# A change to a kernel

A Trainium2 kernel in Tile. Each change is traced through the code before it is run; then its result is given, and at the end why.

## The inputs

From the reference program:

~~~python
D_MODEL = 2048
BATCH = 1
SEQ = 256
DEPTH = 2
RMS_EPS = 1e-5
HEAD_DIM = 64
SWA_Q_HEADS = (D_MODEL // 2) // HEAD_DIM
SWA_GQA_RATIO = 4
SWA_KV_HEADS = SWA_Q_HEADS // SWA_GQA_RATIO
SWA_GROUP = SWA_Q_HEADS // SWA_KV_HEADS
WINDOW = 128
BLOCK = 128
MLSTM_HEADS = 4
MLSTM_V_DIM = (D_MODEL // 2) // MLSTM_HEADS
MLSTM_QK_DIM = MLSTM_V_DIM // 2
MLSTM_CHUNK = 128
GATE_SOFTCAP = 15.0
FOX_HEAD_DIM = 128
FOX_HEADS = D_MODEL // FOX_HEAD_DIM
FOX_BLOCK = 128
FFN_HIDDEN = -(-(8 * D_MODEL) // (3 * 256)) * 256
EVEN_SIZES = (SWA_Q_HEADS * HEAD_DIM, SWA_KV_HEADS * HEAD_DIM, SWA_KV_HEADS * HEAD_DIM,
              MLSTM_HEADS * MLSTM_QK_DIM, MLSTM_HEADS * MLSTM_QK_DIM,
              MLSTM_HEADS * MLSTM_V_DIM, MLSTM_HEADS * MLSTM_V_DIM,
              MLSTM_HEADS, MLSTM_HEADS)
EVEN_IN = sum(EVEN_SIZES)
EVEN_MIX = SWA_Q_HEADS * HEAD_DIM + MLSTM_HEADS * MLSTM_V_DIM
FOX_IN = sum(FOX_SIZES)
FOX_MIX = FOX_HEADS * FOX_HEAD_DIM
def setup_inputs(seed: int = 0) -> dict:
    key = jax.random.key(seed)
    ks = jax.random.split(key, 18)
    f32 = jnp.float32
    n_even = (DEPTH + 1) // 2
    n_odd = DEPTH // 2
    nrm = lambda k, shape, s: s * jax.random.normal(k, shape, f32)
    return {
        'x': nrm(ks[0], (BATCH, SEQ, D_MODEL), 1.0),
        'norm_mix': 1.0 + nrm(ks[1], (DEPTH, D_MODEL), 0.02),
        'norm_ffn': 1.0 + nrm(ks[2], (DEPTH, D_MODEL), 0.02),
        'norm_final': 1.0 + nrm(ks[3], (D_MODEL,), 0.02),
        'w_in_even': nrm(ks[4], (n_even, D_MODEL, EVEN_IN), D_MODEL ** -0.5),
        'w_out_even': nrm(ks[5], (n_even, EVEN_MIX, D_MODEL), EVEN_MIX ** -0.5),
        'swa_sinks': nrm(ks[6], (n_even, SWA_Q_HEADS), 0.5),
        'mlstm_b_i': nrm(ks[7], (n_even, MLSTM_HEADS), 0.1),
        'mlstm_b_f': jax.random.uniform(ks[8], (n_even, MLSTM_HEADS), f32, 3.0, 6.0),
        'mlstm_head_gain': 1.0 + nrm(ks[9], (n_even, MLSTM_HEADS * MLSTM_V_DIM), 0.02),
        'w_in_odd': nrm(ks[10], (n_odd, D_MODEL, FOX_IN), D_MODEL ** -0.5),
        'fox_b_f': jax.random.uniform(ks[11], (n_odd, FOX_HEADS), f32, 1.0, 4.0),
        'w_out_odd': nrm(ks[12], (n_odd, FOX_MIX, D_MODEL), FOX_MIX ** -0.5),
        'w_gate': nrm(ks[13], (DEPTH, D_MODEL, FFN_HIDDEN), D_MODEL ** -0.5),
        'w_up': nrm(ks[14], (DEPTH, D_MODEL, FFN_HIDDEN), D_MODEL ** -0.5),
        'w_down': nrm(ks[15], (DEPTH, FFN_HIDDEN, D_MODEL), FFN_HIDDEN ** -0.5),
    }
def setup_inputs(seed=0):
    import zlib
    import numpy as np
    out = dict(_drawn_inputs(seed))
    spreads = {}
    factors = {'norm_ffn': 2.854,
     'norm_final': 8.649,
     'swa_sinks': 2.866,
     'mlstm_b_i': 64.0,
     'mlstm_head_gain': 6.388}
    for name, (base, spread) in spreads.items():
        noise = np.random.default_rng([zlib.crc32(name.encode()), seed]).standard_normal(out[name].shape)
        drawn = base * np.exp(spread * noise) if base else spread * noise
        out[name] = __import__('jax').numpy.asarray(drawn.astype(out[name].dtype))
    for name, factor in factors.items():
        out[name] = (out[name] * factor).astype(out[name].dtype)
    return out
~~~

## The kernel

This version passes the check below. Parts that the changes do not touch are left out, as marked.

~~~python
from contextlib import ExitStack
import concourse.bass as bass
import concourse.tile as tile
from concourse import mybir
from concourse._compat import with_exitstack
F32 = mybir.dt.float32
BF16 = mybir.dt.bfloat16
F32R = mybir.dt.float32r
U16 = mybir.dt.uint16
AF = mybir.ActivationFunctionType
ALU = mybir.AluOpType
AX = mybir.AxisListType.X
PSUM = bass.MemoryType.PSUM
DRAM = bass.MemoryType.DRAM
P = 128
D = 2048
S = 256
NT = S // P
KT = D // P
FF = 5632
NB = 512
CK = 2
EPS = 1e-5
NEG = -1.0e30
SWA_H, HD, KVH = 16, 64, 4
ML_H, QK, VD = 4, 128, 256
FOX_H, FD = 16, 128
OFF_QS, OFF_KS = 0, 1024
OFF_QM, OFF_KM, OFF_VM, OFF_OM = 1536, 2048, 2560, 3584
CAP = 15.0
FILL = 24
ORDER = ((0, 0), (1, 1), (0, 2), (1, 3), (0, 4), (1, 5), (0, 6), (0, 7))
DOWN = {
    6: ((0, 0), (1, 1), (0, 2), (1, 3), (0, 4), (0, 5)),
    8: ((0, 0), (1, 1), (0, 2), (1, 3), (0, 4), (1, 5), (0, 6), (0, 7)),
}
MID = 6
MID_DOWN = 5
AHEAD = (5, 6)
MIX = ((0, 0), (1, 1), (0, 2), (1, 3), (0, 4), (1, 5), (0, 6), (0, 7))
NX = 3
W_RAWS = 4
LATER = (6, 10, 3, 5)
LATER_DOWN = (5, 6)
RAWS = 4
PARTS = (0, 3, 7, 11)
def mixed_of(order):
    return [p for w, p in order if w]
@with_exitstack
def trunk(
# ... lines 51 to 69 left out
):
    nc = tc.nc
    sp_ = ctx.enter_context(tc.tile_pool(name="split", bufs=1))
    xh = sp_.tile([P, KT, S], F32R, name="xh")
    xl = sp_.tile([P, KT, S], F32R, name="xl")
    mh = sp_.tile([P, KT, S], F32R, name="mh")
    ml = sp_.tile([P, KT, S], F32R, name="ml")
    wp = ctx.enter_context(tc.tile_pool(name="wp", bufs=6))
    wr = ctx.enter_context(tc.tile_pool(name="wr", bufs=4))
    cp = ctx.enter_context(tc.tile_pool(name="cp", bufs=1))
    sm = ctx.enter_context(tc.tile_pool(name="sm", bufs=2))
    fill = ctx.enter_context(tc.tile_pool(name="fill", bufs=1)).tile([P, FILL], F32, name="fill")
    nc.gpsimd.memset(fill[:, 0:8], 0.0)
    pa = ctx.enter_context(tc.tile_pool(name="pa", bufs=4, space=PSUM))
    pm = ctx.enter_context(tc.tile_pool(name="pm", bufs=4, space=PSUM))
    dp = ctx.enter_context(tc.tile_pool(name="dp", bufs=1, space=DRAM))
    warm = cp.tile([P, 1], F32, name="warm")
# ... lines 87 to 89 left out
    gp = early.enter_context(tc.tile_pool(name="gp", bufs=1))
    gn = [gp.tile([2 * KT, P], F32, name=f"gn{i}") for i in range(2)]
    nc.scalar.dma_start(gn[0], norm_mix.rearrange("l (k p) -> (l k) p", p=P))
    def load_raw(w, k0, c0, n, pool=wr, bufs=4):
        raw = pool.tile([P, CK, NB], F32, tag="raw", name="raw", bufs=bufs)
        nc.sync.dma_start(
            raw[:, :, 0:n], w[k0 * P : (k0 + CK) * P, c0 : c0 + n].rearrange("(k p) n -> p k n", p=P)
        )
        return raw
    wi = w_in_even[0]
    h = cp.tile([P, NT, D], F32, name="h")
# ... lines 101 to 106 left out
    ident = cp.tile([P, P], F32, name="ident")
# ... lines 108 to 111 left out
    ones = cp.tile([P, P], F32, name="ones")
    nc.gpsimd.memset(ones, 1.0)
    upper = cp.tile([P, P], F32, name="upper")
# ... lines 115 to 117 left out
    mhalf = cp.tile([P, 8], F32, name="mhalf")
    nc.gpsimd.memset(mhalf, -0.5)
    nc.gpsimd.dma_start(gn[1], norm_ffn.rearrange("l (k p) -> (l k) p", p=P))
    bias_g = cp.tile([P, 8], F32, name="bias_g")
    nc.gpsimd.dma_start(bias_g[:, 0:4], mlstm_b_i[0].partition_broadcast(P))
    nc.gpsimd.dma_start(bias_g[:, 4:8], mlstm_b_f[0].partition_broadcast(P))
    sink = cp.tile([P, SWA_H], F32, name="sink")
    nc.gpsimd.dma_start(sink, swa_sinks[0].partition_broadcast(P))
    bias_f = cp.tile([P, FOX_H], F32, name="bias_f")
    nc.gpsimd.dma_start(bias_f, fox_b_f[0].partition_broadcast(P))
    gT = cp.tile([P, 4 * KT], F32, name="gT")
    def gain_columns(i):
        pg = pm.tile([P, NB], F32, tag="pm", name="pg")
        nc.tensor.transpose(pg[:, 0 : 2 * KT], gn[i], ident[0 : 2 * KT, 0 : 2 * KT])
        nc.vector.tensor_copy(gT[:, 2 * i * KT : 2 * (i + 1) * KT], pg[:, 0 : 2 * KT])
    gain_columns(0)
    latest = [None]
    def load_chunk(w, k0, c0, n):
        raw = ahead.pop(0) if ahead else load_raw(w, k0, c0, n)
        return split_chunk(raw, n)
    def split_chunk(raw, n):
        hi = wp.tile([P, CK, NB], F32R, tag="hi", name="hi")
        lo = wp.tile([P, CK, NB], F32R, tag="lo", name="lo")
        latest[0] = nc.scalar.copy(hi[:, :, 0:n], raw[:, :, 0:n])
        nc.vector.tensor_tensor(
            out=lo[:, :, 0:n], in0=raw[:, :, 0:n], in1=hi[:, :, 0:n].bitcast(F32), op=ALU.subtract
        )
        return hi, lo
    def new_acc():
        return [pa.tile([P, NB], F32, tag="acc", name="acc") for _ in range(NT)]
    later = []
    def run_due(todo, step):
        while todo and todo[0][0] <= step:
            with tc.issue_after(latest[0].ins):
                todo.pop(0)[1]()
    def gemm(acc, lhs, w, c0, n, k_from, k_to, k_all, skew=1, step=0):
        k0 = k_from
        while k0 < k_to:
# ... lines 156 to 170 left out
            k0 += len(chunks) * CK
    def x_of(k):
        return xh[:, k, :], xl[:, k, :]
    def m_of(k):
        return mh[:, k, :], ml[:, k, :]
    def project(w, c0, n):
        acc = new_acc()
        gemm(acc, x_of, w, c0, n, 0, KT, KT)
        return acc
    sums = {}
    def square_sum(key, n):
        if n == 0:
            sums[key] = sm.tile([P, NT, 4], F32, tag="ss", name="ss")
        for t in range(NT):
            junk = sm.tile([P, NB], BF16, tag="junk", name="junk", bufs=1)
            nc.scalar.activation(
                junk, h[:, t, n * NB : (n + 1) * NB], AF.Square, accum_out=sums[key][:, t, n : n + 1]
            )
    def rstd(key):
        tot = sm.tile([P, NT], F32, tag="tot", name="tot")
        nc.vector.reduce_sum(tot, sums[key], axis=AX)
        nc.vector.tensor_scalar(tot, tot, 1.0 / D, EPS, op0=ALU.mult, op1=ALU.add)
        r = sm.tile([P, NT], F32, tag="r", name="r")
        nc.gpsimd.tensor_tensor(out=r, in0=tot, in1=mhalf[:, 0:NT], op=ALU.pow)
        return r
    def whole(hi, lo, pair):
        ks = slice(2 * pair, 2 * pair + 2)
        return lambda full: nc.vector.tensor_tensor(
            out=full, in0=hi[:, ks, :].bitcast(F32), in1=lo[:, ks, :].bitcast(F32), op=ALU.add
        )
    def sums_of(pool, sh, sl, copies, full=None, tags=("tmp", "tmp")):
        if full is None:
            full = pool.tile([P, 2, NT, P], F32, tag=tags[0], name="full")
            copies(full.rearrange("p i t q -> p i (t q)"))
        s = pool.tile([P, 4, P], F32, tag=tags[1], name="s4")
        nc.vector.tensor_tensor(out=s[:, 0, :], in0=full[:, 0, 1, :], in1=full[:, 1, 1, :], op=ALU.add)
        nc.vector.tensor_tensor(out=s[:, 1, :], in0=s[:, 0, :], in1=full[:, 0, 0, :], op=ALU.subtract)
        nc.vector.tensor_tensor(out=s[:, 2, :], in0=full[:, 0, 0, :], in1=full[:, 0, 1, :], op=ALU.subtract)
        nc.vector.tensor_tensor(out=s[:, 3, :], in0=full[:, 1, 0, :], in1=s[:, 1, :], op=ALU.subtract)
        split_plain(sh, sl, s)
    def split_scaled(idx, n, extra=None, joined=None):
        for half in range(2):
            if joined is None:
                pt = pm.tile([P, 2, NT, P], F32, tag="pm", name="pt")
# ... lines 215 to 229 left out
            if extra is not None and pair in mixed_of(ORDER):
                sh, sl, pool = extra
                j = mixed_of(ORDER).index(pair)
                def copies(full):
                    for i in range(2):
                        g = gT[:, idx * KT + 2 * pair + i : idx * KT + 2 * pair + i + 1]
                        nc.scalar.mul(full[:, i, :], pt[:, i, :, :].rearrange("p t q -> p (t q)"), g)
                sums_of(pool, sh[:, j, :, :], sl[:, j, :, :], copies)
    def split_turned(idx, n, flat, turned, extra=None):
        planes = flat.bitcast(U16).rearrange("p (b t n) -> p b t n", b=2, t=NT)
        hu = h[:, :, n * NB : (n + 1) * NB].bitcast(U16).rearrange("p t (n b) -> p t n b", b=2)
        for b in range(2):
            nc.scalar.copy(planes[:, b, :, :], hu[:, :, :, b])
            for t in range(NT):
                nc.sync.dma_start_transpose(turned[:, b, :, t, :], planes[:, b, t, :])
        def join():
            ju = flat.bitcast(U16).rearrange("p (n b) -> p n b", b=2)
            for b in range(2):
                nc.scalar.copy(ju[:, :, b], turned[:, b, :, :, :].rearrange("p k t q -> p (k t q)"))
            split_scaled(idx, n, extra, flat.rearrange("p (k s) -> p k s", k=4))
        return join
    def scrap(fp, n):
        if n % 2 == 0:
            box = fp.tile([P, 4, NB], F32, tag="c", name="box", bufs=1)
            halves = box[:, 0:2, :], box[:, 2:4, :]
        elif n == 3:
            halves = [fp.tile([P, 3, NB], F32, tag=f"sd{i}", name="box", bufs=1)[:, 0:CK, :] for i in range(2)]
        else:
            halves = [fp.tile([P, CK, NB], F32, tag="raw", name="box", bufs=RAWS) for _ in range(2)]
        flat, turned = (a.rearrange("p a n -> p (a n)") for a in halves)
        return flat, turned.bitcast(U16).rearrange("p (b k t q) -> p b k t q", b=2, t=NT, q=P)
    def split_plain(dst_h, dst_l, src):
        nc.scalar.copy(dst_h, src)
        nc.vector.tensor_tensor(out=dst_l, in0=src, in1=dst_h.bitcast(F32), op=ALU.subtract)
    def add_out(acc, n):
        for t in range(NT):
            o = h[:, t, n * NB : (n + 1) * NB]
            nc.vector.tensor_tensor(out=o, in0=acc[t], in1=o, op=ALU.add)
    def transpose_many(dst, srcs):
        m = len(srcs)
        pt = pm.tile([P, 4, P], F32, tag="pm", name="ptm")
        for i, s_ in enumerate(srcs):
            nc.tensor.transpose(pt[:, i, :], s_, ident)
        nc.vector.tensor_copy(dst, pt[:, 0:m, :])
    def attention(sp, q_of, k_of, v_of, dv, scale, bias0, bias1, k_tile, sinks=None, negc=None, s_bufs=2):
        s = sp.tile([P, 4, 3 * P], F32, tag="s", name="s", bufs=s_bufs)
        for b, cols, bias in ((0, P, bias0), (1, S, bias1)):
            pq = [pm.tile([P, 2, cols], F32, tag="pm", name=f"p{b}") for _ in range(2)]
            for j in range(4):
                nc.tensor.matmul(pq[j % 2][:, j // 2, :], q_of(j, b), k_of(j)[:, 0:cols], start=True, stop=True)
            for half in range(2):
                hs = slice(half, 4, 2)
                nc.vector.scalar_tensor_tensor(
                    out=s[:, hs, b * P : b * P + cols],
                    in0=pq[half],
                    scalar=scale,
                    in1=bias[:, hs, :],
                    op0=ALU.mult,
                    op1=ALU.add,
                )
        parts = (slice(0, P), slice(P, 3 * P))
        mx = sm.tile([P, NT, 4], F32, tag="mx", name="mx")
        for b in range(NT):
            nc.vector.reduce_max(mx[:, b, :], s[:, :, parts[b]], axis=AX)
        neg = sm.tile([P, NT, 4], F32, tag="neg", name="neg")
        den = sm.tile([P, NT, 4], F32, tag="den", name="den")
        if sinks is not None:
            sk = sinks[:, None, :].broadcast_to([P, NT, 4])
            nc.vector.tensor_tensor(out=mx, in0=mx, in1=sk, op=ALU.max)
            nc.vector.tensor_scalar(neg, mx, -1.0, None, op0=ALU.mult)
        else:
            nc.vector.tensor_tensor(out=mx, in0=mx, in1=negc, op=ALU.subtract)
            nc.vector.scalar_tensor_tensor(
                out=neg, in0=negc, scalar=-1.0, in1=mx, op0=ALU.mult, op1=ALU.subtract
            )
        for b in range(NT):
# ... lines 306 to 310 left out
        if sinks is not None:
            es = sm.tile([P, NT, 4], F32, tag="es", name="es")
            nc.vector.tensor_tensor(out=es, in0=neg, in1=sk, op=ALU.add)
            nc.scalar.activation(es, es, AF.Exp)
            nc.vector.tensor_tensor(out=den, in0=den, in1=es, op=ALU.add)
        rec = sm.tile([P, NT, 4], F32, tag="rec", name="rec")
        nc.vector.reciprocal(rec, den)
# ... lines 318 to 321 left out
        def rest():
            t0 = sp.tile([P, 4, S], F32, tag="t0", name="t0", bufs=1)
            t1 = sp.tile([P, 4, P], F32, tag="t1", name="t1", bufs=1)
            for half in range(2):
                pt = pm.tile([P, 2, S], F32, tag="pm", name="pp")
                for jj in range(2):
                    j = 2 * half + jj
                    for b in range(NT):
                        nc.tensor.transpose(pt[:, jj, b * P : (b + 1) * P], s[:, j, b * P : (b + 1) * P], ident)
                nc.scalar.copy(t0[:, 2 * half : 2 * half + 2, :], pt)
            pt = pm.tile([P, 4, P], F32, tag="pm", name="pp1")
            for j in range(4):
                nc.tensor.transpose(pt[:, j, :], s[:, j, 2 * P : 3 * P], ident)
            nc.vector.tensor_copy(t1, pt)
            def pv(po, j):
                nc.tensor.matmul(po, v_of(j, 0), t0[:, j, :], start=True, stop=False)
                nc.tensor.matmul(po[:, P : 2 * P], v_of(j, 1), t1[:, j, :], start=False, stop=True)
            per = P // dv
            for q in range(0, 4 // per, 2):
                po = pm.tile([P, 2, S], F32, tag="pm", name="po")
                for i in range(2):
                    for u in range(per):
                        pv(po[u * dv : (u + 1) * dv, i, :], (q + i) * per + u)
                ks = slice(k_tile + q, k_tile + q + 2)
                split_plain(mh[:, ks, :], ml[:, ks, :], po)
        return rest
    def spare_halves():
        return [
            tuple(
                m[:, 8 + 4 * a : 12 + 4 * a, :].rearrange("p k s -> p (k s)").rearrange("p (c n) -> p c n", c=2)
                for m in (mh, ml)
            )
            for a in range(2)
        ]
    def out_proj(w, idx, key, extra):
        last, rest = KT - 4, []
        for n0 in (0, 2):
            accs = [new_acc() for _ in range(2)]
            for i in range(2):
                gemm(accs[i], m_of, w, (n0 + i) * NB, NB, 0, last, KT, step=6 * i)
            for i in range(2):
                gemm(accs[i], m_of, w, (n0 + i) * NB, NB, last, KT, KT, step=6)
                add_out(accs[i], n0 + i)
                (later if n0 == 0 else rest).append(
                    (LATER[n0 + i], split_turned(idx, n0 + i, *scrap(extra[2], n0 + i), extra))
                )
                square_sum(key, n0 + i)
        return rest
    def three(o, ah, al, hi, lo, start, stop):
        nc.tensor.matmul(o, ah, hi, start=start, stop=False)
        nc.tensor.matmul(o, ah, lo, start=False, stop=False)
        nc.tensor.matmul(o, al, hi, start=False, stop=stop)
    def bank(par, name):
        return pm.tile([P, NB], F32, tag="pm", name=name) if par else pa.tile([P, NB], F32, tag="acc", name=name)
    def pair_group(fp, par, lhs, sums, mats, order, todo=(), halves=None):
        plain = [[bank(par, "acc") for _ in range(NT)] for _ in range(2)]
        todo = list(todo)
        prods = None
        kinds = [kind for kind, _ in order]
        t0, t1 = slice(0, P), slice(P, 2 * P)
        for pos, (kind, pair) in enumerate(order):
            k0 = 2 * pair
            if not kind:
                last = pos == len(order) - 1
                walk = [(i, t) for i in range(CK) for t in range(NT)]
                if last:
                    walk.sort(key=lambda it: it[1])
                for m, (w, c0) in enumerate(mats):
                    hi, lo = load_chunk(w, k0, c0, NB)
                    run_due(todo, pos)
                    for i, t in walk:
                        ah, al = lhs(k0 + i)
                        ts = slice(t * P, (t + 1) * P)
                        three(
                            plain[m][t], ah[:, ts], al[:, ts], hi[:, i, :], lo[:, i, :],
                            pos == 0 and i == 0, last and i == CK - 1,
                        )
                continue
            first, last = 1 not in kinds[:pos], 1 not in kinds[pos + 1 :]
            if first:
                prods = [bank(1 - par, "prod") for _ in range(4)]
            ra, rb = (load_raw(w, k0, c0, NB, fp, W_RAWS if halves else RAWS) for w, c0 in mats)
            hg, lg = split_chunk(ra, NB)
            run_due(todo, pos)
            t4 = ra if halves else fp.tile([P, 2, NB], F32, tag="t4", name="t4", bufs=1)
            ta, tb, tc_, td = (
                (ra[:, 0, :], rb[:, 0, :], rb[:, 1, :], ra[:, 1, :])
                if halves
                else (t4[:, 0, :], t4[:, 1, :], ra[:, 0, :], ra[:, 1, :])
            )
            hu = wp.tile([P, CK, NB], F32R, tag="hi", name="hi")
            lu = wp.tile([P, CK, NB], F32R, tag="lo", name="lo")
# ... lines 414 to 419 left out
            for src in (ra, rb) if halves else (t4, ra):
                if halves:
                    hs, ls = halves.pop(0)
                    halves.append((hs, ls))
                else:
                    hs = fp.tile([P, 2, NB], F32R, tag="ht", name="ht")
                    ls = fp.tile([P, 2, NB], F32R, tag="lt", name="lt")
                split_plain(hs, ls, src)
                parts.append((hs, ls))
            where = ((0, 0), (1, 0), (1, 1), (0, 1)) if halves else ((0, 0), (0, 1), (1, 0), (1, 1))
            ht = [parts[a][0][:, b, :] for a, b in where]
            lt = [parts[a][1][:, b, :] for a, b in where]
            sh, sl = sums(pair)
            xa, la = lhs(k0)
            xb, lb = lhs(k0 + 1)
            three(prods[0], xa[:, t0], la[:, t0], hg[:, 0, :], lg[:, 0, :], first, last)
            three(plain[0][0], xb[:, t0], lb[:, t0], hg[:, 1, :], lg[:, 1, :], False, False)
            three(plain[1][0], sh[:, 3, :], sl[:, 3, :], hu[:, 1, :], lu[:, 1, :], False, False)
            three(prods[1], sh[:, 0, :], sl[:, 0, :], ht[0], lt[0], first, last)
            three(prods[2], sh[:, 2, :], sl[:, 2, :], ht[1], lt[1], first, last)
            three(prods[3], sh[:, 1, :], sl[:, 1, :], ht[2], lt[2], first, last)
            three(plain[0][1], xb[:, t1], lb[:, t1], ht[3], lt[3], False, False)
        c = fp.tile([P, 4, NB], F32, tag="c", name="c", bufs=1)
        nc.scalar.copy(c[:, 0, :], prods[0])
        nc.vector.tensor_tensor(out=c[:, 2, :], in0=prods[3], in1=c[:, 0, :], op=ALU.add)
        nc.vector.tensor_tensor(out=c[:, 1, :], in0=prods[2], in1=c[:, 2, :], op=ALU.add)
        nc.vector.tensor_tensor(out=c[:, 3, :], in0=prods[1], in1=c[:, 1, :], op=ALU.add)
        nc.vector.tensor_tensor(out=c[:, 2, :], in0=prods[1], in1=c[:, 2, :], op=ALU.add)
        return plain, c
    def ffn(layer, fp, sx, sd, key, todo, idx_next=None, key_next=None, finish=None):
        r = rstd(key)
        def sums_x(pair):
            j = mixed_of(ORDER).index(pair)
            return sx[0][:, j, :, :], sx[1][:, j, :, :]
        for g0, g1 in zip(PARTS, PARTS[1:]):
            end = g1 == PARTS[-1]
            nk = 4 * (g1 - g0)
            order = DOWN[nk // 2]
            for g in range(g0, g1):
                par = (g1 - 1 - g) % 2
                plain, c = pair_group(
                    fp, par, x_of, sums_x, [(w_gate[layer], g * NB), (w_up[layer], g * NB)], ORDER, todo
                )
                todo = []
                for m in range(2):
                    for t in range(NT):
                        o = c[:, 2 * m + t, :]
                        nc.vector.tensor_tensor(out=o, in0=plain[m][t], in1=o, op=ALU.add)
                for t in range(NT):
                    nc.scalar.activation(c[:, t, :], c[:, t, :], AF.Silu, scale=r[:, t : t + 1])
                for t in range(NT):
                    nc.vector.scalar_tensor_tensor(
                        out=c[:, t, :], in0=c[:, 2 + t, :], scalar=r[:, t : t + 1], in1=c[:, t, :], op0=ALU.mult, op1=ALU.mult
                    )
                if g == g1 - 1 and nk < 16:
                    for half in range(2):
                        pt = bank(par, "pf").rearrange("p (i q) -> p i q", i=2)
                        for i in range(2):
                            cs = (2 * half + i) * P
                            for t in range(NT):
                                nc.tensor.transpose(pt[:, i, t * P : (t + 1) * P], c[:, t, cs : cs + P], ident)
                        pair = 2 * (g - g0) + half
                        k = 2 * pair
                        split_plain(mh[:, k : k + 2, :], ml[:, k : k + 2, :], pt)
                        if pair in mixed_of(order):
                            j = mixed_of(order).index(pair)
                            sums_of(
# ... lines 487 to 491 left out
                turned = [fp.tile([P, 4, NT, P], U16, tag="tmp", name="turned") for _ in range(2)]
                for b in range(2):
                    nc.scalar.copy(flat[:, b, :, :], cu[:, 0:2, :, b])
                    for t in range(NT):
                        nc.sync.dma_start_transpose(turned[b][:, :, t, :], flat[:, b, t, :])
                def join(c=c, turned=turned, g=g, g0=g0, order=order):
                    ct = c[:, 0:2, :].rearrange("p a n -> p (a n)")
                    cb = ct.bitcast(U16).rearrange("p (n b) -> p n b", b=2)
# ... lines 500 to 516 left out
                todo = [(MID if g < g1 - 1 else MID_DOWN, join)]
            def sums_d(pair, order=order):
                j = mixed_of(order).index(pair)
                return sd[0][:, j, :, :], sd[1][:, j, :, :]
            def close(acc, n):
                if not end:
                    add_out(acc, n)
                elif idx_next is None:
                    finish(acc, n, gf)
                else:
                    add_out(acc, n)
                    if n < 1:
                        todo.append((LATER_DOWN[n], split_turned(idx_next, n, *scrap(fp, n))))
                    else:
                        split_scaled(idx_next, n)
                    square_sum(key_next, n)
            gf = None
            wd = w_down[layer][4 * g0 * P : 4 * g1 * P, :]
            for n0 in (0, 2):
# ... lines 536 to 545 left out
                if end and idx_next is None:
                    gf = fp.tile([P, D], F32, tag="c", name="gf", bufs=1)
# ... lines 548 to 554 left out
    def close_layer(layer, w_out, idx, key, **rest):
        with tc.tile_pool(name=f"fp{layer}", bufs=2) as fp:
            nx = len(mixed_of(ORDER))
            nd = max(len(mixed_of(o)) for o in DOWN.values())
            sx = [fp.tile([P, nx, 4, P], F32R, name=f"sx{i}", bufs=1) for i in range(2)]
            todo = out_proj(w_out, idx, key, (*sx, fp))
            sd = [fp.tile([P, nd, 4, P], F32R, tag=f"sd{i}", name=f"sd{i}", bufs=1) for i in range(2)]
            ffn(layer, fp, sx, sd, key, todo, **rest)
# ... lines 563 to 571 left out
    with tc.tile_pool(name="ev", bufs=1) as ev:
        dist = ev.tile([P, S], F32, name="dist")
        nc.gpsimd.iota(dist, pattern=[[-1, S]], base=P, channel_multiplier=1, allow_small_or_imprecise_dtypes=True)
# ... lines 575 to 580 left out
        future = ev.tile([P, P], F32, name="future")
# ... lines 582 to 585 left out
        gain = ev.tile([P, ML_H * VD], F32, name="gain")
        nc.gpsimd.dma_start(gain, mlstm_head_gain[0].partition_broadcast(P))
        def natural(sp, acc, n, name, scale=r):
            t_ = sp.tile([P, NT, n], F32, tag=name, name=name)
            for t in range(NT):
                nc.scalar.mul(t_[:, t, :], acc[t][:, 0:n], scale[:, t : t + 1])
            return t_
        with tc.tile_pool(name="sw", bufs=1) as sw:
            nk = KVH * HD
            kd = sw.tile([P, NT, KVH, 2, HD], F32, name="kd")
            vs = sw.tile([P, NT, nk], F32, name="vs")
# ... lines 597 to 603 left out
            ks = sw.tile([P, KVH, S], F32, name="ks")
# ... lines 605 to 609 left out
            def swa(g, qn):
                qt = sw.tile([P, 2, S], F32, tag="qt", name="qt", bufs=2)
# ... lines 612 to 619 left out
                bias = sw.tile([P, 4, S], F32, tag="alibi", name="bias", bufs=2)
# ... lines 621 to 623 left out
                def half_of(j):
                    return slice((j % 2) * HD, (j % 2 + 1) * HD)
# ... lines 626 to 641 left out
        og = ev.tile([P, NT, ML_H * VD], F32, name="og")
        def gate_out(acc, c0, n):
            for t in range(NT):
                o = og[:, t, c0 : c0 + n]
                nc.scalar.activation(o, acc[t][:, 0:n], AF.Sigmoid, scale=r[:, t : t + 1])
                nc.gpsimd.tensor_tensor(out=o, in0=o, in1=gain[:, c0 : c0 + n], op=ALU.mult)
        acc = project(wi, OFF_OM + 768, 256 + 8)
        gates = ev.tile([P, NT, 8], F32, name="gates")
# ... lines 650 to 654 left out
        nc.scalar.activation(gates, gates, AF.Tanh, scale=1.0 / CAP)
        nc.vector.tensor_scalar(gates, gates, CAP, None, op0=ALU.mult)
        ig = gates[:, :, 0:4]
        nlf = ev.tile([P, NT, 4], F32, name="nlf")
        nc.scalar.activation(nlf, gates[:, :, 4:8], AF.Exp, scale=-1.0)
        nc.scalar.activation(nlf, nlf, AF.Ln, bias=1.0)
        pu = pm.tile([P, NB], F32, tag="pm", name="pu")
# ... lines 662 to 666 left out
        ut = ev.tile([4, 2 * P + 1], F32, name="ut")
        nc.vector.tensor_copy(ut, pu[0:4, 0 : 2 * P + 1])
        mt = ev.tile([4, S], F32, name="mt")
        edge = ev.tile([4, 2], F32, name="edge")
# ... lines 671 to 678 left out
        pn = pm.tile([P, NB], F32, tag="pm", name="pn")
# ... lines 680 to 685 left out
        nat = ev.tile([P, 3, NT, 4], F32, name="nat")
        nc.vector.tensor_copy(nat.rearrange("p a c h -> p (a c h)"), pn[:, 0:24])
        un = ev.tile([P, NT, 4], F32, name="un")
        nc.vector.tensor_tensor(out=un, in0=ig, in1=nat[:, 0, :, :], op=ALU.add)
        ex = ev.tile([P, 4, 4], F32, name="ex")
# ... lines 691 to 694 left out
        sel = ev.tile([4, ML_H, P], F32, name="sel")
# ... lines 696 to 699 left out
        with tc.tile_pool(name="mp", bufs=1) as mp:
            dt_ = mp.tile([P, ML_H, NT, P], F32, name="dt_")
            for g in range(2):
                pb = pm.tile([P, 2, NT, P], F32, tag="pm", name="pb")
# ... lines 704 to 720 left out
            rq = sm.tile([P, NT], F32, tag="rq", name="rq")
            nc.vector.tensor_scalar(rq, r, QK**-0.5, None, op0=ALU.mult)
            qm = natural(mp, project(wi, OFF_QM, NB), NB, "qm", scale=rq)
            qsc = mp.tile([P, ML_H, QK], F32, name="qsc")
# ... lines 725 to 728 left out
            qmt = mp.tile([P, ML_H, S], F32, name="qmt")
            qst = mp.tile([P, ML_H, P], F32, name="qst")
# ... lines 731 to 737 left out
            kmt = mp.tile([P, ML_H, S], F32, name="kmt")
# ... lines 739 to 743 left out
            kw = mp.tile([P, ML_H, QK], F32, name="kw")
# ... lines 745 to 748 left out
            for c in range(NT):
                pq = pm.tile([P, ML_H, P], F32, tag="pm", name="pq")
# ... lines 751 to 754 left out
            ve = mp.tile([P, NT, ML_H, VD + 1], F32, name="ve")
            nc.gpsimd.memset(ve[:, :, :, VD : VD + 1], 1.0)
            ce = mp.tile([P, ML_H, VD + 1], F32, name="ce")
            def mlstm(hh):
                pc = pm.tile([P, NB], F32, tag="pm", name="pc")
                nc.tensor.matmul(pc[:, 0 : VD + 1], kw[:, hh, :], ve[:, 0, hh, :], start=True, stop=True)
                nc.vector.tensor_copy(ce[:, hh, :], pc[:, 0 : VD + 1])
                hv = mp.tile([P, NT, VD], F32, tag="hv", name="hv", bufs=2)
                st = sm.tile([P, 4, NT], F32, tag="st", name="st")
                for c in range(NT):
                    po = pm.tile([P, NB], F32, tag="pm", name="pom")
# ... lines 766 to 775 left out
                    junk = sm.tile([P, NB], BF16, tag="junk", name="junk", bufs=1)
# ... lines 777 to 788 left out
                pt = pm.tile([P, 2, S], F32, tag="pm", name="ptv")
# ... lines 790 to 794 left out
            for g in range(2):
                acc = project(wi, OFF_VM + g * NB, NB)
                for t in range(NT):
                    nc.scalar.mul(
                        ve[:, t, 2 * g : 2 * g + 2, 0:VD],
                        acc[t].rearrange("p (h e) -> p h e", e=VD),
# ... lines 801 to 804 left out
    close_layer(0, w_out_even[0], 2, "f0", idx_next=1, key_next="m1")
    r1 = rstd("m1")
    wi1 = w_in_odd[0]
    with tc.tile_pool(name="od", bufs=1) as od:
        sx = [od.tile([P, NX, 4, P], F32R, name=f"sx{i}") for i in range(2)]
        def nat1(acc, n, name, bufs=1):
            t_ = od.tile([P, NT, n], F32, tag=name, name=name, bufs=bufs)
            for t in range(NT):
                nc.scalar.mul(t_[:, t, :], acc[t][:, 0:n], r1[:, t : t + 1])
            return t_
        VT = 2 * FD
        c_v = 2 * FOX_H * FD
        acc = project(wi1, c_v + 14 * FD, VT + FOX_H)
        fg = od.tile([P, NT, FOX_H], F32, name="fg")
        for t in range(NT):
            nc.vector.scalar_tensor_tensor(
                out=fg[:, t, :],
                in0=acc[t][:, VT : VT + FOX_H],
                scalar=r1[:, t : t + 1],
                in1=bias_f,
                op0=ALU.mult,
                op1=ALU.add,
            )
        vtail = nat1(acc, VT, "vtail")
        v3 = nat1(project(wi1, c_v + 3 * NB, VT), VT, "v3")
        nl = od.tile([P, NT, FOX_H], F32, name="nl")
        nc.scalar.activation(nl, fg, AF.Abs)
        nc.scalar.activation(nl, nl, AF.Exp, scale=-1.0)
        nc.scalar.activation(nl, nl, AF.Ln, bias=1.0)
        nc.vector.scalar_tensor_tensor(out=nl, in0=fg, scalar=0.0, in1=nl, op0=ALU.min, op1=ALU.subtract)
        nc.vector.tensor_scalar(nl, nl, -1.0, None, op0=ALU.mult)
        pc = pm.tile([P, NB], F32, tag="pm", name="pcf")
        nc.tensor.matmul(pc[:, 0:FOX_H], upper, nl[:, 0, :], start=True, stop=True)
        nc.tensor.matmul(pc[:, FOX_H : 2 * FOX_H], ones, nl[:, 0, :], start=True, stop=False)
        nc.tensor.matmul(pc[:, FOX_H : 2 * FOX_H], upper, nl[:, 1, :], start=False, stop=True)
        negc = od.tile([P, NT, FOX_H], F32, name="negc")
        nc.vector.tensor_copy(negc.rearrange("p t h -> p (t h)"), pc[:, 0 : 2 * FOX_H])
        pr = pm.tile([P, NB], F32, tag="pm", name="prf")
        nc.tensor.matmul(pr[0:FOX_H, 0:P], nl[:, 0, :], upper, start=True, stop=True)
        nc.tensor.matmul(pr[0:FOX_H, P:S], nl[:, 0, :], ones, start=True, stop=False)
        nc.tensor.matmul(pr[0:FOX_H, P:S], nl[:, 1, :], upper, start=False, stop=True)
        negct = od.tile([FOX_H, S], F32, name="negct")
        nc.vector.tensor_copy(negct, pr[0:FOX_H, 0:S])
        scratch = dp.tile([FOX_H, S], F32, name="scratch")
        nc.gpsimd.dma_start(scratch, negct)
        def decay(i):
            heads = slice(4 * i, 4 * i + 4)
            cb1 = od.tile([P, 4, S], F32, tag="cb1", name="cb1")
            nc.gpsimd.dma_start(cb1, scratch[heads, :].partition_broadcast(P))
            cb0 = od.tile([P, 4, P], F32, tag="cb0", name="cb0")
            for dst, src in ((cb0, cb1[:, :, 0:P]), (cb1[:, :, P:S], cb1[:, :, P:S])):
                nc.gpsimd.affine_select(
                    out=dst, in_=src, pattern=[[0, 4], [-1, P]], compare_op=ALU.is_ge, fill=NEG, base=0, channel_multiplier=1
                )
            return cb0, cb1
        def turn(src, dst):
            planes = dst.rearrange("p k s -> p (k s)").bitcast(U16).rearrange("p (b t n) -> p b t n", b=2, t=NT)
            turned = src.rearrange("p t n -> p (t n)").bitcast(U16).rearrange("p (b k t q) -> p b k t q", b=2, t=NT, q=P)
            su = src.bitcast(U16).rearrange("p t (n b) -> p t n b", b=2)
            for b in range(2):
                nc.scalar.copy(planes[:, b, :, :], su[:, :, :, b])
            for b in range(2):
                for t in range(NT):
                    nc.sync.dma_start_transpose(turned[:, b, :, t, :], planes[:, b, t, :])
            def join():
                du = dst.rearrange("p k s -> p (k s)").bitcast(U16).rearrange("p (n b) -> p n b", b=2)
                for b in range(2):
                    nc.scalar.copy(du[:, :, b], turned[:, b, :, :, :].rearrange("p k t q -> p (k t q)"))
            return join
        for j, pair in enumerate(mixed_of(MIX)):
            sums_of(od, sx[0][:, j, :, :], sx[1][:, j, :, :], whole(xh, xl, pair), tags=("t0", "t1"))
        def sums_x(pair):
            j = mixed_of(MIX).index(pair)
            return sx[0][:, j, :, :], sx[1][:, j, :, :]
        halves = spare_halves()
        rest = None
        for i in range(4):
            qt = od.tile([P, 4, S], F32, tag="qt", name="qtf")
            kt = od.tile([P, 4, S], F32, tag="kt", name="ktf")
            plain, c = pair_group(
                od, 0, x_of, sums_x, [(wi1, i * NB), (wi1, FOX_H * FD + i * NB)], MIX, halves=halves
            )
            for m in range(2):
                for t in range(NT):
                    o = c[:, 2 * m + t, :]
                    nc.vector.tensor_tensor(out=o, in0=plain[m][t], in1=o, op=ALU.add)
                    nc.scalar.mul(o, o, r1[:, t : t + 1])
            for m, dst in enumerate((qt, kt)):
                if i < 3:
                    later.append((AHEAD[m], turn(c[:, 2 * m : 2 * m + 2, :], dst)))
                    continue
                for g in range(0, 4, 2):
                    transpose_many(
                        dst[:, g : g + 2, :].rearrange("p g (t q) -> p (g t) q", q=P),
                        [c[:, 2 * m + t, (g + u) * FD : (g + u + 1) * FD] for u in range(2) for t in range(NT)],
                    )
            if rest is not None:
                rest()
            cb0, cb1 = decay(i)
            vn = nat1(project(wi1, c_v + i * NB, NB), NB, "vn") if i < 3 else v3
            def v_of(j, b, i=i, vn=vn):
                if i == 3 and j >= 2:
                    return vtail[:, b, (j - 2) * FD : (j - 1) * FD]
                return vn[:, b, j * FD : (j + 1) * FD]
            rest = attention(
                od,
                lambda j, b, qt=qt: qt[:, j, b * P : (b + 1) * P],
                lambda j, kt=kt: kt[:, j, :],
                v_of,
                FD,
                FD**-0.5,
                cb0,
                cb1,
                4 * i,
                negc=negc[:, :, 4 * i : 4 * i + 4],
                s_bufs=1,
            )
        rest()
    ov = out[0].rearrange("(t p) d -> p t d", p=P)
    fs = cp.tile([P, NT, 4], F32, name="fs")
    ft = cp.tile([P, 3, NT], F32, name="ft")
    def finish(acc, n, gf):
        ns = slice(n * NB, (n + 1) * NB)
        for t in range(NT):
            o = h[:, t, ns]
            nc.vector.tensor_tensor(out=o, in0=acc[t], in1=o, op=ALU.add)
            junk = sm.tile([P, NB], BF16, tag="junk", name="junk", bufs=1)
            nc.scalar.activation(junk, o, AF.Square, accum_out=fs[:, t, n : n + 1])
# ... lines 933 to 935 left out
            if n == 2:
                nc.vector.reduce_sum(part, fs[:, t, 0:3], axis=AX)
                nc.vector.tensor_scalar(part, part, 1.0 / D, EPS, op0=ALU.mult, op1=ALU.add)
            if n < 3:
                continue
            nc.vector.tensor_scalar(mean, fs[:, t, 3:4], 1.0 / D, part, op0=ALU.mult, op1=ALU.add)
            nc.gpsimd.tensor_tensor(out=rs, in0=mean, in1=mhalf[:, 0:1], op=ALU.pow)
            nc.scalar.mul(h[:, t, 0 : 2 * NB], h[:, t, 0 : 2 * NB], rs)
            nc.vector.tensor_scalar(h[:, t, 2 * NB : 3 * NB], h[:, t, 2 * NB : 3 * NB], rs, None, op0=ALU.mult)
            nc.vector.scalar_tensor_tensor(out=o, in0=o, scalar=rs, in1=gf[:, ns], op0=ALU.mult, op1=ALU.mult)
# ... lines 946 to 949 left out
_INS = [
# ... lines 951 to 967 left out
_OUTS = [((1, S, D), "float32")]
def kernel(**inputs):
    import numpy as _np
    import concourse.bacc as _bacc
    import concourse.tile as _tile
    from concourse import mybir as _mybir
    from concourse.bass_utils import run_bass_kernel_spmd as _run
    nc = _bacc.Bacc("TRN2", target_bir_lowering=False, num_devices=1, dynamic_dma_scratch_size=2048)
    arrays, args = {}, []
    for name in _INS:
        a = _np.ascontiguousarray(inputs[name])
        arrays[f"in_{name}_dram"] = a
        args.append(
            nc.dram_tensor(f"in_{name}_dram", a.shape, _mybir.dt.from_np(a.dtype), kind="ExternalInput").ap()
        )
    for i, (shape, dtype) in enumerate(_OUTS):
        dt = _mybir.dt.from_np(_np.dtype(dtype))
        args.append(nc.dram_tensor(f"out_{i}_dram", shape, dt, kind="ExternalOutput").ap())
    with _tile.TileContext(nc, schedule_with_timeline_sim=True) as tc:
        trunk(tc, *args)
    r = _run(nc, [arrays], core_ids=[0])
    return r.results[0]["out_0_dram"]
~~~

## The check

Each version is built for the chip and then run in the instruction-level simulator with its race detector on. The run must end, and the outputs must be finite and agree with the reference within bounds. A version can fail by a data race, a semaphore race, a deadlock, NaN or inf, wrong values, a read of memory that it has not written, or a refusal by the build. The simulator fills memory that was never written with NaN and refuses most reads of bytes that still belong to an earlier tile. Tile gives a tile its slot at its first write; tiles of one tag take their slots in the order in which the code first writes them, while other ready work may be reordered; a deadlock over slots is found when the kernel is built. The race detector takes semaphore waits and drains, with what follows from them, as order. Queue order serves between TensorE's matmuls and transposes, except in the row-tile case below; on another engine it does not order a compute instruction's write after an earlier compute instruction's read, whatever the distance. It also counts as data races, when nothing orders them, two engines on one PSUM bank and 32-partition quadrant, reads included; two matmuls from different row tiles of one tiling mode into one bank and quadrant; and two Pool instructions in which different Q7 cores both read or both write the same 16 partitions, the cores being counted from each operand's start partition. A wait on an engine's compute instruction covers its earlier compute instructions. Most reads of SBUF or PSUM bytes last written under another tensor's name are refused, padding included.

## Change 1, to the kernel above

~~~diff
--- before.py
+++ after.py
@@ -271,7 +271,7 @@
         for i, s_ in enumerate(srcs):
             nc.tensor.transpose(pt[:, i, :], s_, ident)
         nc.vector.tensor_copy(dst, pt[:, 0:m, :])
-    def attention(sp, q_of, k_of, v_of, dv, scale, bias0, bias1, k_tile, sinks=None, negc=None, s_bufs=2):
+    def attention(sp, q_of, k_of, v_of, dv, scale, bias0, bias1, k_tile, sinks=None, negc=None, s_bufs=2, causal=False):
         s = sp.tile([P, 4, 3 * P], F32, tag="s", name="s", bufs=s_bufs)
         for b, cols, bias in ((0, P, bias0), (1, S, bias1)):
             pq = [pm.tile([P, 2, cols], F32, tag="pm", name=f"p{b}") for _ in range(2)]
@@ -286,6 +286,11 @@
                     in1=bias[:, hs, :],
                     op0=ALU.mult,
                     op1=ALU.add,
+                )
+            if causal:
+                o = s[:, :, 2 * b * P : (2 * b + 1) * P]
+                nc.gpsimd.affine_select(
+                    out=o, in_=o, pattern=[[0, 4], [-1, P]], compare_op=ALU.is_ge, fill=NEG, base=0, channel_multiplier=1
                 )
         parts = (slice(0, P), slice(P, 3 * P))
         mx = sm.tile([P, NT, 4], F32, tag="mx", name="mx")
@@ -851,12 +856,7 @@
             heads = slice(4 * i, 4 * i + 4)
             cb1 = od.tile([P, 4, S], F32, tag="cb1", name="cb1")
             nc.gpsimd.dma_start(cb1, scratch[heads, :].partition_broadcast(P))
-            cb0 = od.tile([P, 4, P], F32, tag="cb0", name="cb0")
-            for dst, src in ((cb0, cb1[:, :, 0:P]), (cb1[:, :, P:S], cb1[:, :, P:S])):
-                nc.gpsimd.affine_select(
-                    out=dst, in_=src, pattern=[[0, 4], [-1, P]], compare_op=ALU.is_ge, fill=NEG, base=0, channel_multiplier=1
-                )
-            return cb0, cb1
+            return cb1
         def turn(src, dst):
             planes = dst.rearrange("p k s -> p (k s)").bitcast(U16).rearrange("p (b t n) -> p b t n", b=2, t=NT)
             turned = src.rearrange("p t n -> p (t n)").bitcast(U16).rearrange("p (b k t q) -> p b k t q", b=2, t=NT, q=P)
@@ -877,18 +877,20 @@
             j = mixed_of(MIX).index(pair)
             return sx[0][:, j, :, :], sx[1][:, j, :, :]
         halves = spare_halves()
-        rest = None
-        for i in range(4):
-            qt = od.tile([P, 4, S], F32, tag="qt", name="qtf")
-            kt = od.tile([P, 4, S], F32, tag="kt", name="ktf")
-            plain, c = pair_group(
-                od, 0, x_of, sums_x, [(wi1, i * NB), (wi1, FOX_H * FD + i * NB)], MIX, halves=halves
-            )
+        def pair_nat(c0, c1, todo=()):
+            plain, c = pair_group(od, 0, x_of, sums_x, [(wi1, c0), (wi1, c1)], MIX, todo, halves)
             for m in range(2):
                 for t in range(NT):
                     o = c[:, 2 * m + t, :]
                     nc.vector.tensor_tensor(out=o, in0=plain[m][t], in1=o, op=ALU.add)
-                    nc.scalar.mul(o, o, r1[:, t : t + 1])
+            return c
+        rest, vs = None, []
+        for i in range(4):
+            qt = od.tile([P, 4, S], F32, tag="qt", name="qtf")
+            kt = od.tile([P, 4, S], F32, tag="kt", name="ktf")
+            c = pair_nat(i * NB, FOX_H * FD + i * NB)
+            for a in range(2 * NT):
+                nc.scalar.mul(c[:, a, :], c[:, a, :], r1[:, a % NT : a % NT + 1])
             for m, dst in enumerate((qt, kt)):
                 if i < 3:
                     later.append((AHEAD[m], turn(c[:, 2 * m : 2 * m + 2, :], dst)))
@@ -900,9 +902,20 @@
                     )
             if rest is not None:
                 rest()
-            cb0, cb1 = decay(i)
-            vn = nat1(project(wi1, c_v + i * NB, NB), NB, "vn") if i < 3 else v3
-            def v_of(j, b, i=i, vn=vn):
+            cb1 = decay(i)
+            if i == 0:
+                todo, later[:] = list(later), []
+                c = pair_nat(c_v, c_v + NB, todo)
+                for m in range(2):
+                    v = od.tile([P, NT, NB], F32, tag="vn", name="vn", bufs=2)
+                    for t in range(NT):
+                        nc.scalar.mul(v[:, t, :], c[:, 2 * m + t, :], r1[:, t : t + 1])
+                    vs.append(v)
+            elif i == 1:
+                vs.append(nat1(project(wi1, c_v + 2 * NB, NB), NB, "vn", bufs=2))
+            else:
+                vs.append(v3)
+            def v_of(j, b, i=i, vn=vs[i]):
                 if i == 3 and j >= 2:
                     return vtail[:, b, (j - 2) * FD : (j - 1) * FD]
                 return vn[:, b, j * FD : (j + 1) * FD]
@@ -913,11 +926,12 @@
                 v_of,
                 FD,
                 FD**-0.5,
-                cb0,
+                cb1[:, :, 0:P],
                 cb1,
                 4 * i,
                 negc=negc[:, :, 4 * i : 4 * i + 4],
                 s_bufs=1,
+                causal=True,
             )
         rest()
     ov = out[0].rearrange("(t p) d -> p t d", p=P)
~~~

### Trace

**Step 1. The hunks in order.**
- `attention` gains `causal=False`.
- After each block's scores it may run a Pool `affine_select` in place on `s[:, :, 2*b*P:(2*b+1)*P]`, tag "s".
- `decay` drops tag "cb0" and both selects, and returns `cb1` alone.
- `pair_nat` wraps `pair_group` with `todo` and `halves`, and adds `plain` into `c`. The scaling by `r1` moves to the loop.
- V projection: at i=0 a second `pair_group` makes two "vn" tiles (bufs=2) and drains `later` into `todo`. At i=1 a `project` makes the third. From i=2 on, `v3` is appended.
- The attention call passes `cb1[:, :, 0:P]`, `cb1` and `causal=True`.

**Step 2. Does the mask land on the right columns?** Block 0 writes `s[:, hs, 0:128]` and block 1 writes `s[:, hs, 128:384]`. The selects cover 0:128 for b=0 and 256:384 for b=1. The second is keys 128..255 against queries 128..255, the diagonal block. The pattern `[[0, 4], [-1, P]]` with `channel_multiplier=1` keeps q - k >= 0. The operand is SBUF, four rows of 128, as it was in `decay`, so Pool never touches PSUM. `reduce_max` is traced after the select, and Tile draws the edge from Pool to VectorE. Every column of `s` is written by `scalar_tensor_tensor` before the select reads it. The SWA call keeps `causal=False`. The mask is sound.

**Step 3. Does the removal of the selects leave `cb1` unordered?** The removed blocks carried the Pool reads and writes of `cb1`. Now its DMA writes it and `scalar_tensor_tensor` reads it as `bias[:, hs, :]`, with `bias0` of width 128 against `pq[half]` [P, 2, 128]. The next `decay` writes a new tile of the one-slot tag after those reads. Both waits come from Tile's tracking. This closes.

**Step 4. Scaling.** `for a in range(2 * NT)` multiplies `c[:, a, :]` by `r1` column `a % NT`: a=0,1,2,3 takes t=0,1,0,1. `c` holds plane 2*m + t, so the tokens match. For V the multiplication happens while copying into `v`, once per plane.

**Step 5. Which V does each i use?** At i=0, `vs` receives two tiles, columns c_v and c_v+512. At i=1 it receives c_v+1024 at index 2. At i=2 it receives `v3` at index 3, and at i=3 `v3` again at index 4. `vs[i]` for i=0..3 gives blocks 0, 1, 2 and v3. The third "vn" takes the slot of the first, whose last readers are the `pv` matmuls in `rest()` of i=0. That runs at i=1 before `project`, so the slot frees. The index bookkeeping is right.

**Step 6. Who runs the entries of `later`?** For i < 3 the loop still does `later.append((AHEAD[m], turn(c[:, 2 * m : 2 * m + 2, :], dst)))`. `turn` writes 16-bit planes into `dst` (qt or kt) and DMA-transposes them into `c`. Only the returned `join` rebuilds float32 values in `dst`. The list is drained through `run_due`, which `pair_group` calls on its own `todo` argument. For `later` itself the caller must be in the left-out part of `gemm`, reached by `project` and `out_proj`.

- i=0: `todo, later[:] = list(later), []` hands both joins to the V `pair_group`. `run_due(todo, pos)` runs them at pos 5 and 6, before that group's `c` is first written at its end. Tag "c" has one slot, and both reads of the old `c` precede the new one. Sound.
- i=1: two new entries are appended, then `project(wi1, c_v + 2 * NB, NB)` enters `gemm`, as each such iteration did before. Sound.
- i=2: two entries are appended, then `vs.append(v3)`. No `project`, no `gemm`, and no `todo` is passed. The joins do not run.
- i=3: `pair_nat(i * NB, FOX_H * FD + i * NB)` is called with `todo=()`, so they do not run here either.

In the old code i=2 still called `project`, and only i=3 lacked one; there `transpose_many` fills qt and kt directly. The condition `i < 3` did not move when the last `project` moved from i=2 to i=1.

**Step 7. What does attention at i=2 read?** `q_of` and `k_of` read qt and kt as float32 while they hold planes: b=0 is a run of low halves, b=1 a run of high halves. The bytes are written under those names, so no unwritten read arises. Two random low halves form a float32 with exponent 255 about once in 256 words, so if the program ran, NaN or inf would reach the scores. Whether it gets to run is next.

**Step 8. When do the two joins finally appear?** The next `gemm` traced is in layer 1's `out_proj`, after `od` has closed. The joins then read `turned`, which is the `c` of i=2, and write qt and kt of i=2.

Tag "c" has `bufs=1`. The `c` of i=3 gets its slot at `nc.scalar.copy(c[:, 0, :], prods[0])`, which needs the `c` of i=2 released, and that release depends on all its accessors, both joins included. Tags "qtf" and "ktf" tiles share one slot each too, with the same demand.

**Step 9. Can the joins be moved ahead of that?** `run_due` wraps them in `tc.issue_after(latest[0].ins)`, placing them behind a ScalarE split of an `out_proj` chunk. The entries are due at steps 5 and 6. `out_proj` runs k from 0 to 12 in chunks of two, six chunks for i=0, with `step=6 * i` for the second, so step 6 is the seventh chunk if steps count chunks.

The "hi" tag has six slots, so the seventh chunk needs a matmul of the first to have released one. That matmul needs an "acc" bank. All four of `pa` hold `plain` of i=3 (`par` is 0), released only by `in0=plain[m][t], in1=o`, where `o` lies in the `c` of i=3. That `c` waits for the joins. The ring closes: join, chunk split, "hi" slot, `out_proj` matmul, acc bank, addition into `c`, slot of `c`, join. In addition, tiles of `fp1` that reuse `od`'s space would need `od`'s tiles released. The left-out `gemm` lines fix the exact step, but not the lack of any drain at i=2.

**Step 10. Other places.** In the V group at i=0, `halves` reuses `mh` and `ml` from k=8 on, while `rest` of i=0 writes k 0..3, so they are disjoint. Its `c` waits for the i=0 joins, already issued. `rest(2)` writes k 8..11 after the i=3 group's matmuls have been traced, so the tracked order holds. The extra "vn" tile costs 4 KiB per partition against 2 KiB given back by cb0; no total can be formed.

**Step 11. Weighing.** The mask, V indices and scaling hold. The fault is certain: the i=2 joins have no consumer before attention, nor before the next user of `c`. Were it to run, NaN from unjoined planes would follow. The slot cycle is met earlier, at scheduling, so a deadlock found by the build is the forecast.

Verdict before the run: it deadlocks (chance of passing: 3 in 100).

### Result

The version deadlocked.

~~~text
DeadlockException: Deadlock detected!
Tile c_11369 (needed by I-11370, InstTensorCopy from kernel.py::448) is waiting for a slot of tag 'c' (without tag= or offset=, a tile's tag is its name) of pool 'od' (bufs=1); all of that tag's slots are held by c_10946.
Tile acc_11533 (needed by I-11543, InstMatmult from kernel.py::168) is waiting for a slot of tag 'acc' (without tag= or offset=, a tile's tag is its name) of pool 'pa' (bufs=4); all of that tag's slots are held by acc_11058, acc_11059, acc_11060, acc_11061.
Tile raw_11721 (needed by I-11722, InstDMACopy from kernel.py::95) is waiting for a slot of tag 'raw' (without tag= or offset=, a tile's tag is its name) of pool 'wr' (bufs=4); all of that tag's slots are held by raw_11647, raw_11667, raw_11685, raw_11703.
Tile hi_11649 (needed by I-11651, InstTensorCopy from kernel.py::141) is waiting for a slot of tag 'hi' (without tag= or offset=, a tile's tag is its name) of pool 'wp' (bufs=6); all of that tag's slots are held by hi_11539, hi_11557, hi_11575, hi_11593, hi_11611, hi_11629.
If the tiles on a line above must be live at the same time, raise bufs= for their tag or give some of them another tag.
  line 1000, in kernel: with _tile.TileContext(nc, schedule_with_timeline_sim=True) as tc:
~~~

## Trying a fix

Step 6 found it: at i=2 only `vs.append(v3)` remains, so both joins stay in `later`. They read c_10946, which keeps the one "c" slot from c_11369; the acc, hi and raw waits follow from that.

~~~diff
--- before.py
+++ after.py
@@ -915,4 +915,6 @@
                 vs.append(nat1(project(wi1, c_v + 2 * NB, NB), NB, "vn", bufs=2))
             else:
+                while later:
+                    later.pop(0)[1]()
                 vs.append(v3)
             def v_of(j, b, i=i, vn=vs[i]):
~~~

Both joins of i=2 are now traced before its attention and before the next `c`, so qt and kt hold float32 values and the slot of "c" comes free. They wait only for their transposes. At i=3 the list is empty. What remains open is the space of two "vn" tiles, 4 KiB more against 2 KiB given back, and the rounding of V from the mixed products; neither looks likely to fail. Chance of passing: 87 in 100.

The patched version passed the check.

The run confirms that draining `later` at i=2 cures the fault, and that neither the "vn" space nor V's rounding fails the check; the patched version was not run on a chip. The change stays whole. The two joins lose their placement through `tc.issue_after`, and no `project` stands between their transposes and attention at i=2. No other place needs mending: i=3 appends nothing and finds the list empty.

## Why change 1 failed

A tile's slot frees only after all the tile's accessors, and a deferred accessor counts wherever it is traced at last. The rule comes from the code and the message. Before the change, every trip that appended joins also called `project` before its attention, so they were traced ahead of the next `c`; only i=3 had no such call, and it appended nothing.

On a chip. The build stops while the instructions are being ordered, so no program exists and nothing reaches a chip.

The trace in hindsight. The forecast was right, and step 6 decided it: no `project` and no `todo` at i=2. Step 9 then named three of the four tags that the message lists, `c`, `acc` and `hi`; it left out the full `raw` tag behind them.

One step has false words. Step 8's 'Tags "qtf" and "ktf"' are names; the tags are `qt` and `kt`, with one slot each.

Step 9 does not separate the two joins. The printed ids suggest that the first, due at the sixth chunk, had its hi slot, and that the second, behind the split of the seventh, closes the ring.

Step 6 inferred the drain inside `gemm` from left-out lines, and step 9 supposed that steps count chunks; the message fits both. Step 7's NaN was not run. Step 10 could form no space total; the patched version passes with both "vn" tiles.

To carry over. When a change removes or moves a call that also drains a list of deferred work, check for every loop trip that appends to the list which later call runs the entries, and whether that call comes before the first reader of their results and before the next tile that needs a slot which the entries still hold; with a one-slot tag that is the very next tile.
